# A change to a kernel

A Trainium2 kernel in raw Bass. Each change is traced through the code before it is run; then its result is given, and at the end why.

## The inputs

From the reference program:

~~~python
D_MODEL = 1024
BATCH = 1
SEQ = 512
DEPTH = 1
DEC_BATCH = 8
DEC_SEQ = 16
PAST_LEN = 512
CHUNK = 64
QBLOCK = 128
DA_HEADS = 4
DA_DV = D_MODEL // 2 // DA_HEADS
DA_DH = DA_DV // 2
DA_QK = DA_HEADS * 2 * DA_DH
DA_WIDTH = DA_HEADS * DA_DV
GDN_HEADS = 4
GDN_DV = D_MODEL // 2 // GDN_HEADS
GDN_DK = GDN_DV
GDN_WIDTH = GDN_HEADS * GDN_DV
GDN_QKV = GDN_HEADS * (2 * GDN_DK + GDN_DV)
CONV_W = 4
IN_COLS = 2 * DA_QK + DA_WIDTH + GDN_QKV + 2 * GDN_HEADS + GDN_WIDTH
MIX_WIDTH = DA_WIDTH + GDN_WIDTH
X_HEADS = 4
X_DH = D_MODEL // X_HEADS
N_MEM = 256
N_GROUPS = 4
E_PER_GROUP = 8
N_EXPERTS = N_GROUPS * E_PER_GROUP
TOP_K = 2
D_EXPERT = 256
NORM_EPS = 1e-6
NEG_INF = -1e30
kernel_name = 'hybrid_diffattn_gdn_hmoe_stream_step'
~~~

The reference program's inputs, by name, type and shape:

~~~text
x_prompt: float32 [1, 512, 1024]
x_sample: float32 [8, 16, 1024]
cache_diff_k: float32 [1, 8, 512, 4, 128]
cache_diff_v: float32 [1, 8, 512, 4, 128]
state_gdn_conv: float32 [1, 8, 3, 1536]
state_gdn: float32 [1, 8, 4, 128, 128]
cache_mem_k: float32 [1, 8, 256, 4, 256]
cache_mem_v: float32 [1, 8, 256, 4, 256]
mem_prompt: float32 [1, 256, 1024]
g_mix: float32 [1, 1024]
w_in: float32 [1, 1024, 3592]
lam_q1: float32 [1, 64]
lam_k1: float32 [1, 64]
lam_q2: float32 [1, 64]
lam_k2: float32 [1, 64]
g_subln: float32 [1, 128]
conv_w: float32 [1, 4, 1536]
a_log: float32 [1, 4]
dt_bias: float32 [1, 4]
g_gdn_out: float32 [1, 128]
w_out: float32 [1, 1024, 1024]
g_cross: float32 [1, 1024]
g_mem: float32 [1, 1024]
w_ck: float32 [1, 1024, 1024]
w_cv: float32 [1, 1024, 1024]
w_cq: float32 [1, 1024, 1024]
w_co: float32 [1, 1024, 1024]
g_ffn: float32 [1, 1024]
w_grp: float32 [1, 1024, 4]
b_grp: float32 [1, 4]
w_rt: float32 [1, 1024, 32]
b_rt: float32 [1, 32]
w_gate: float32 [1, 32, 1024, 256]
w_up: float32 [1, 32, 1024, 256]
w_down: float32 [1, 32, 256, 1024]
g_final: float32 [1024]
~~~

## The kernel

This version passes the check below. Parts that the changes do not touch are left out, as marked.

~~~python
from contextlib import ExitStack
import numpy as np
import concourse.bass as bass
from concourse import mybir
F32 = mybir.dt.float32
U32 = mybir.dt.uint32
ALU = mybir.AluOpType
ACT = mybir.ActivationFunctionType
AX = mybir.AxisListType
P = 128
D = 1024
KC = D // P
NT = 5
NTP = 4
SEQ = 512
NB = 8
TB = 16
H = 4
MEM = 256
CONV = 4
NG, NE, TOPK = 4, 32, 2
EPG = NE // NG
CAP = 64
NPAIR = TOPK * NT * P
MAXMORE = NPAIR // CAP
# ... lines 26 to 32 stand in the diff
GW = 3 + SEQ + NB * (TB + 3)
GS = 3 + SEQ
def constant_columns():
    p = np.arange(P)[:, None]
    f = np.arange(P)[None, :]
    same = p // TB == f // TB
    cols = {}
    cols["ident"] = (p == f) * 1.0
    cols["minus_half"] = np.full((P, 8), -0.5)
    cols["ones"] = np.ones((P, P))
    cols["cum_p"] = (p <= f) * 1.0
    cols["cum_s"] = ((p <= f) & same) * 1.0
    cols["low_p"] = np.where(f < p, 0.0, -BIG)
    cols["low_s"] = np.where((f < p) & same, 0.0, -BIG)
    cols["up_p"] = np.where(f >= p, 0.0, -BIG)
    cols["up_s"] = np.where((f >= p) & same, 0.0, -BIG)
    cols["blk16"] = same * 1.0
    for s in (32, 64, 128):
        cols[f"lev{s}"] = ((p // s == f // s) & (p // (s // 2) > f // (s // 2))) * 1.0
    cols["stream_off"] = np.repeat(np.where(np.arange(NB)[:, None] == f // TB, 0.0, -BIG).reshape(1, -1), P, 0)
    cols["stream_row"] = (p // TB == np.arange(NB)[None, :]) * 1.0
    row = np.arange(P)
    h, m, q = row // 32, (row // 16) % 2, row % 16
    cols["pick"] = (h * 16 + q)[:, None] == np.arange(64)[None, :]
    cols["map0"] = (m == 0)[:, None]
    cols["map1"] = (m == 1)[:, None]
    cols["capacities"] = np.repeat(CAP * np.arange(1, NT * P // CAP)[None] * 1.0, P, 0)
    cols["minus_one"] = np.full((P, 1), -1.0)
    cols["qk_scale"] = np.repeat(np.array([[P] * 4 + [1.0] * 4]), P, 0)
    cols["group_less"] = np.repeat(np.arange(4.0)[None] - 4.0, P, 0)
    cols["group_of"] = np.repeat((np.arange(NE) // EPG)[None] - 4.0, P, 0)
    cols["iota32"] = np.repeat(np.arange(NE)[None] * 1.0, P, 0)
    cols["more"] = np.repeat(np.arange(NMORE)[None] * 1.0, P, 0)
    cols["more_slot0"] = np.repeat(CAP * np.arange(NMORE)[None] * 1.0, P, 0)
    pair = p + P * np.arange(TOPK * NT)[None, :]
    cols["pair_token"] = np.stack([pair - FAR, pair % (NT * P) - FAR], 2).reshape(P, -1)
    cols["place"] = np.repeat(np.arange(1, CAP + 1)[None] * 1.0, P, 0)
    cols["half_far"] = p // CAP + 2 * FAR
    return {k: np.asarray(v, np.float32) for k, v in cols.items()}
CONST = constant_columns()
CONST_AT, _at = {}, 0
for _k, _v in CONST.items():
    CONST_AT[_k] = (_at, _v.shape[1])
    _at += _v.shape[1]
NCONST = _at
class Steps:
    def __init__(self, sem, name, names):
        self.groups = []
        self.of = {}
        for i, group in enumerate(names.split("|")):
            group = group.split()
            self.groups.append([sem(f"{name}{i or ''}"), len(group), 0])
            for k, step in enumerate(group):
                assert step not in self.of
                self.of[step] = (i, k)
# ... lines 88 to 90 left out
    def __getitem__(self, name):
        return self.groups[self.of[name][0]][0]
    def after(self, it, name):
        i, k = self.of[name]
        n = self.groups[i][1]
        return it * n + (k + 1 + 2 * n)
    def step(self, name):
        i, k = self.of[name]
        group = self.groups[i]
        assert group[2] % group[1] == k, (name, k, group)
        group[2] += 1
        return group[0]
def weight_jobs():
    own = lambda what: [(what, t, 0) for t in range(NT)]
    wide = lambda what, n: [(what, m, c) for m in range(n) for c in range(2)]
    project = (
        [("dq", m, c) for m in range(4) for c in range(2)] + own("dk") + own("dv")
        + [("conv", m, c) for m in range(12) for c in range(2)] + [("gab", 0, c) for c in range(2)] + own("gz")
# ... lines 109 to 111 left out
    return {"project": project, "mix": mix, "memory": memory, "cq": wide("cq", KC),
            "co": [("co", t, n) for n in range(2) for t in range(NTP)] + [("co", NTP, n) for n in range(2)]}
JOBS = weight_jobs()
ORDER = [job for group in ("project", "mix", "memory", "cq", "co") for job in JOBS[group]]
JOB_BANK = [7 if job[0] == "mix" and job[1] < NTP else n % (2 if job[0] in ("conv", "gz", "gab") else 4)
            for n, job in enumerate(ORDER)]
# ... lines 118 to 124 left out
MIX_JOBS = [n for n, job in enumerate(ORDER) if job[0] == "mix" and job[1] < NTP]
MEM_JOBS = [n for n, job in enumerate(ORDER) if job[0] in ("mk", "mv")]
CO_JOBS = [n for n, job in enumerate(ORDER) if job[0] == "co"]
LAST_OF = {job[0]: n for n, job in enumerate(ORDER)}
UNIT = {}
for _n, _u in enumerate(
    ["dq", "dk", "dv", "conv0", "conv1", "conv2", "gz"] + [f"da{b}" for b in range(NB)]
# ... lines 132 to 134 left out
WSLOT = 6 * D
def unit_of(job):
    what, a, b = job
    if what == "conv":
        return UNIT[f"conv{a // 4}"]
# ... lines 140 to 144 left out
GDN_ACT = "sq0 sq1 EG eg qT D DT Mt M2 M2t M4 M4t M8 T0 T1 T2 w osq | mix"
# ... lines 146 to 150 left out
def build_encoder_step(nc, a):
    ctx = ExitStack()
    with ctx:
# ... lines 154 to 160 left out
        x_buf = sb("x", [P, NT * D])
        x = x_buf[:, :].rearrange("p (t d) -> p t d", t=NT)
        act_a = sb("act_a", [P, KC, NT * P])
        act_b = sb("act_b", [P, KC * NT * P])
        attn = sb("attn", [P, 3 * NT * 512])
        conv = sb("conv", [P, 12 * GW])
        gz = sb("gz", [P, NT, 512])
        W = sb("W", [P, 2, WSLOT])
        scr = sb("scr", [P, 3, D])
        small = sb("small", [P, 768])
        by_row = sb("by_row", [P, 4 * KC + 12 * CONV])
        gains = by_row[:, 0:4 * KC].rearrange("p (i c) -> p i c", i=4)
        convw = by_row[:, 4 * KC:].rearrange("p (m j) -> p m j", m=12)
        gdn_g = sb("gdn_g", [P, 2 * 128])
        w_gab = sb("w_gab", [P, KC, 8])
        def C(name, h=None):
            at, n = CONST_AT[name]
            v = const[:, at:at + n]
            return v if h is None else v.unsqueeze(1).to_broadcast([P, h, n])
        free = [0]
        def little(n):
            free[0] += n
            assert free[0] <= 768
# ... lines 184 to 188 left out
        dk_tok = act_b[:, 0:2560].rearrange("p (t c) -> p t c", t=NT)
        cv = conv[:, :].rearrange("p (m c) -> p m c", m=12)
# ... lines 191 to 200 left out
        s_job = sem("jobs_computed")
# ... lines 202 to 226 left out
        def norm_act_tile(act, k, t, src, sem_, value):
# ... lines 228 to 235 left out
            nc.scalar.activation(scr[:, 2, :], src, ACT.Square, accum_out=ssq[k][:, t:t + 1]).then_inc(s.step(f"sq{t}"), 1)
        def norm_pool_tile(pool, k, t):
# ... lines 238 to 242 left out
            nc.gpsimd.tensor_scalar(rstd[k][:, c], ssq[k][:, c], 1.0 / D, EPS, ALU.mult, ALU.add).then_inc(s.step(f"ms{t}"), 1)
            pool.wait_ge(s[f"ms{t}"], s.after(0, f"ms{t}"))
            nc.gpsimd.tensor_tensor(rstd[k][:, c], rstd[k][:, c], C("minus_half")[:, 0:1], ALU.pow).then_inc(s.step(f"rn{t}"), 1)
        def norm_dve_rows(dve, k, t, src):
# ... lines 247 to 254 left out
            nc.vector.tensor_scalar(scr[:, t % 2, :], src, rstd[k][:, t:t + 1], None, ALU.mult).then_inc(s.step(f"xn{t}"), 1)
        def norm_dve_out(dve, k, t, gain, dst):
            for i, ab in enumerate("ab"):
                dve.wait_ge(n_pe[k][f"tr{t}{ab}"], n_pe[k].after(0, f"tr{t}{ab}"))
                o = dst[:, 4 * i:4 * i + 4, t * P:(t + 1) * P]
                g = gain[:, 4 * i:4 * i + 4].unsqueeze(2).to_broadcast([P, 4, P])
                nc.vector.tensor_tensor(o, quarters(bank[4 + 2 * (t % 2) + i]), g, ALU.mult).then_inc(n_dve[k].step(f"ev{t}{ab}"), 1)
        def norm_pe_tile(pe, k, t):
# ... lines 263 to 266 left out
            for i, ab in enumerate("ab"):
# ... lines 268 to 271 left out
                for c in range(4):
                    q = 4 * i + c
                    mm = nc.tensor.transpose(quarters(bank[4 + 2 * (t % 2) + i])[:, c, :], scr[:, t % 2, q * P:(q + 1) * P], ident)
                mm.then_inc(s.step(f"tr{t}{ab}"), 1)
        def norm_dve(dve, k, src, gain, dst):
            n = NORMS[k]
            for t in range(n - 1):
                norm_dve_rows(dve, k, t, src(t))
                if t >= 1:
                    norm_dve_out(dve, k, t - 1, gain, dst)
            norm_dve_out(dve, k, n - 2, gain, dst)
            norm_dve_rows(dve, k, n - 1, src(n - 1))
            norm_dve_out(dve, k, n - 1, gain, dst)
        def x_tile(t):
            return x[:, t, :]
        def slot(n):
            return W[:, n % 2, 0:4096].rearrange("p (c n) -> p c n", c=KC)
        spare = [W[:, 0, 4096:], W[:, 1, 4096:]]
        s_co = [sem(f"w_co_loaded{n}") for n in range(2)]
        def co_chunk(n, c):
            return spare[c // 4][:, 512 * (c % 4):512 * (c % 4) + 512] if n == 0 else conv[:, 512 * c:512 * c + 512]
        def run_jobs(pe, names, src, between=None, only=None, chunks=range(KC)):
            at = -1
            for n, job in enumerate(ORDER):
                what, ja, jb = job
                if what not in names or (only is not None and n not in only):
# ... lines 298 to 305 left out
                if unit is not None and first and chunks[0] == 0:
                    pe.wait_ge(s_w[unit % 2], 16 * W_COUNT[unit])
                m = bank_before(n)
                if m is not None and chunks[0] == 0:
                    pe.wait_ge(taken(m), taken_count(m))
                out = bank[JOB_BANK[n]]
                for c in chunks:
                    if what == "gab":
                        cols = slice(0, 512) if jb == 0 else slice(512, 640)
                        mm = nc.tensor.matmul(out[0:8, 0:cols.stop - cols.start], w_gab[:, c, :], src[:, c, cols],
                                              start=c == 0, stop=c == KC - 1)
                    elif what in ("dq", "conv", "cq"):
                        cols = slice(0, 512) if jb == 0 else slice(512, 640)
                        m = ja % 4
                        mm = nc.tensor.matmul(out[:, 0:cols.stop - cols.start], slot(unit)[:, c, m * P:(m + 1) * P],
                                              src[:, c, cols], start=c == 0, stop=c == KC - 1)
                    else:
                        w = co_chunk(jb, c) if what == "co" else slot(unit)[:, c, :]
                        mm = nc.tensor.matmul(out[:, :], src[:, c, ja * P:(ja + 1) * P], w, start=c == 0, stop=c == KC - 1)
                        if c == KC - 1:
                            mm.then_inc(s_job, 1)
                    if between is not None:
                        between(at, c)
                if what in ("dq", "conv", "cq", "gab") and chunks[-1] == KC - 1:
                    mm.then_inc(s_job, 1)
        gabT = act_b[0:8, 4480:4480 + NT * P]
        gab = bank[3][:, 0:8 * NT]
        def take_jobs(me, eng, names, dst, between=None, only=None):
            at = -1
            for n, job in enumerate(ORDER):
                if job[0] not in names or evacuator(n) != me or (only is not None and n not in only):
                    continue
                at += 1
                if between is not None:
                    between(at)
                eng.wait_ge(s_job, n + 1)
                for i, (o, b, scale) in enumerate(dst(job, bank[JOB_BANK[n]])):
# ... lines 343 to 351 left out
        def project_dst(job, b):
# ... lines 353 to 357 left out
            if what == "conv":
# ... lines 359 to 364 left out
            return [({"dk": dk_tok, "dv": dv, "gz": gz}[what][:, ja, :], b[:, :], 1.0)]
# ... lines 366 to 370 left out
        LAST_JOB = {unit_of(job): n for n, job in enumerate(ORDER)}
        def load_weight(eng, name, src, cols):
# ... lines 373 to 376 left out
            if n - 2 in LAST_JOB:
                eng.wait_ge(s_job, LAST_JOB[n - 2] + 1)
            eng.dma_start(slot(n), src.rearrange("(c p) n -> p c n", p=P)[:, :, cols]).then_inc(s_w[n % 2], 16)
# ... lines 380 to 390 left out
        hist = act_b[0:NB * 3, 2560:4096]
        tails = act_b[:, 4096:4096 + 12 * 27].rearrange("p (m c) -> p m c", m=12)
        tails_tok = act_b[0:27, 2560:4096]
# ... lines 394 to 399 left out
        def prep_sync_load(sp):
            for i, n in enumerate(("lam_q1", "lam_k1", "lam_q2", "lam_k2")):
# ... lines 402 to 508 left out
        c_act = steps("conv_silu", "silu0 silu3 silu6 silu9 gz")
        taps = scr[:, :, :].rearrange("p a b -> p (a b)")[:, 0:4 * NY].rearrange("p (j c) -> p j c", j=CONV)
        def conv_act_one(act, m):
            for jb in range(2):
                n = ORDER.index(("conv", m, jb))
# ... lines 514 to 522 left out
        def conv_pool_one(pool, m):
            for jb in range(2):
                n = ORDER.index(("conv", m, jb))
# ... lines 526 to 534 left out
        def gate_act(act):
            act.wait_ge(taken(LAST_OF["gz"]), taken_count(LAST_OF["gz"]))
            act.wait_ge(taken(LAST_OF["gz"] - 1), taken_count(LAST_OF["gz"] - 1))
            nc.scalar.activation(gz[:, :, :], gz[:, :, :], ACT.Silu).then_inc(c_act.step("gz"), 1)
# ... lines 539 to 546 left out
        osq, on = x_buf[:, 3072:3584], x_buf[:, 3584:4096]
# ... lines 548 to 559 left out
        def beside(u):
            if u < 12:
                return [ORDER.index(("conv", u, jb)) for jb in range(2)]
            return [ORDER.index(("gab", 0, c)) for c in range(2)] if u == 12 else [ORDER.index(("gz", u - 13, 0))]
        def da_pe(pe):
            d_pe.arm(pe)
            o_pe.arm(pe)
            for u in range(UN + 2):
# ... lines 568 to 580 left out
                run_jobs(pe, ("conv", "gz", "gab"), act_a, None, beside(u)[:1])
# ... lines 582 to 591 left out
                run_jobs(pe, ("conv", "gz", "gab"), act_a, None, beside(u)[1:])
# ... lines 593 to 600 left out
        def da_dve(dve):
            d_dve.arm(dve)
            o_dve.arm(dve)
            for u in range(UN + 2):
# ... lines 605 to 628 left out
                take_jobs("dve", dve, ("conv", "gz", "gab"), project_dst, None, beside(u))
        def head_norm_dve(dve, s, s_act, s_pool, t, b, gain, osq, on, part=None):
# ... lines 631 to 635 left out
                nc.vector.tensor_tensor(h4(on), h4(b[:, :]), b4(oss), ALU.mult).then_inc(s.step("on"), 1)
# ... lines 637 to 643 left out
        def da_act(act):
# ... lines 645 to 647 left out
            for u in range(UN + 2):
# ... lines 649 to 660 left out
                take_jobs("act", act, ("conv", "gz", "gab"), project_dst, None, beside(u)[:1])
# ... lines 662 to 669 left out
                take_jobs("act", act, ("conv", "gz", "gab"), project_dst, None, beside(u)[1:])
# ... lines 671 to 678 left out
            act.wait_ge(s_job, len(JOBS["project"]))
# ... lines 680 to 700 left out
        s_KT = act_b[:, 0:2048]
        da_oT = act_b[:, 4608:5120].rearrange("p (h t) -> p h t", h=H)
# ... lines 703 to 707 left out
        def kv_slot(first_unit, k, cross):
            w = W[:, (first_unit + k) % 2, 0:4096]
            n = 2 if cross else 4
            return (w[:, 0:2048].rearrange("p (m c) -> p m c", m=n), w[:, 2048:4096].rearrange("p (m c) -> p m c", m=n))
        def streams_sync(sp, first_unit, ck, cvv, s_pe, part=None):
            def one(b, k):
                if isinstance(b, int):
                    sp.wait_ge(s_job, LAST_JOB[first_unit + b - 2] + 1)
# ... lines 716 to 718 left out
                def src(c):
                    v = c[0][b] if isinstance(b, int) else c[0][bass.ds(b, 1)].rearrange("o t h c -> (o t) h c")
                    return v.rearrange("(t p) h c -> p t (h c)", p=P)
                sp.dma_start(kk, src(ck)).then_inc(s_kv[k], 16)
                sp.dma_start(vv, src(cvv)).then_inc(s_kv[k], 16)
# ... lines 724 to 726 left out
            if part != 0:
                with sp.Fori(1, NB // 2) as i:
                    one(sp.snap(2 * i), 0)
                    one(sp.snap(2 * i + 1), 1)
        def das_pe_stage(pe, b, k, stage):
# ... lines 732 to 759 left out
            elif stage == 6:
                pe.wait_ge(das_dve["pT"], das_dve.after(b, "pT"))
                for c in range(5):
                    for h in range(H):
                        v = vv[:, c, h * P:(h + 1) * P] if c < 4 else sv_[:, h * P:(h + 1) * P]
                        mm = nc.tensor.matmul(bank[6][32 * h:32 * h + 32, 0:P], s_aT[:, 64 * c + 16 * h:64 * c + 16 * h + 32], v,
                                              start=c == 0, stop=c == 4, skip_group_check=True)
# ... lines 767 to 860 left out
        gs_act, gs_pe, gs_dve, gs_pool = (steps("gdn_s_" + e, n) for e, n in (
            ("act", "sq0 sq1 EG eg qT D DT Mt M2 M2t M4 M4t M8 w osq | mix"),
# ... lines 863 to 873 left out
        scr_ = scr[:, :, :].rearrange("p a b -> p (a b)")
# ... lines 875 to 877 left out
        state = act_b[:, 4096:4608]
        states = act_b[:, 0:4096].rearrange("p (h b v) -> p h b v", h=H, b=NB)
# ... lines 880 to 890 left out
        def turn4(pe, out, src):
            for h in range(H):
                mm = nc.tensor.transpose(quarters(out)[:, h, :], h4(src)[:, h, :], ident)
            return mm
        BESIDE = [0, 1, 2, 3, 4, 5, 6, 7, 15, 16, 17, 18, 19, 20, 21, 22]
        mix_out = conv[:, 0:NTP * D].rearrange("p (t d) -> p t d", t=NTP)
# ... lines 897 to 906 left out
        def gdn_pe_tile(pe, t, sample, side, before):
# ... lines 908 to 933 left out
            if before:
# ... lines 935 to 958 left out
            if not sample:
                for l in range(3):
# ... lines 961 to 968 left out
                    pe.wait_ge(sd[f"W{l}"], sd.after(t, f"W{l}"))
# ... lines 970 to 975 left out
        def gdn_pe_prompt(pe):
            g_pe.arm(pe)
            das_pe.arm(pe)
            def tile(t, before):
                def side(i):
                    das_pe_stage(pe, 2 * t + i // STAGES, i // STAGES, i % STAGES)
                gdn_pe_tile(pe, t, False, side, before)
# ... lines 983 to 1032 left out
        def gdn_act_out(act, s, sp_, t, dst):
            act.wait_ge(sp_["oT"], sp_.after(t, "oT"))
            nc.scalar.copy(dst, quarters(bank[3])).then_inc(s.step("mix"), 1)
        def gdn_act_tile(act, t, sample, side, before):
# ... lines 1037 to 1049 left out
            nc.scalar.activation(SD, SD, ACT.Exp).then_inc(s.step("D"), 1)
# ... lines 1051 to 1055 left out
            for n in ("sq2", "sq4"):
# ... lines 1057 to 1060 left out
                if n == "sq2" and before:
# ... lines 1062 to 1087 left out
        def gdn_act(act):
# ... lines 1089 to 1091 left out
            def tile(t, before):
                gdn_act_tile(act, t, False, lambda i: das_act_stage(act, 2 * t + i // STAGES, i % STAGES), before)
# ... lines 1094 to 1105 left out
        def gdn_pool(pool):
# ... lines 1107 to 1131 left out
            for i in range(3):
                src = cv[:, 4 * i:4 * i + 4, GS:GW].rearrange("p m (b c) -> p m b c", b=NB)[:, :, :, 0:TB]
                ins = nc.gpsimd.tensor_copy(stage[:, 4 * i:4 * i + 4, :].rearrange("p m (b c) -> p m b c", b=NB), src)
# ... lines 1135 to 1140 left out
        def gdn_dve_out(dve, t, sample, part):
# ... lines 1142 to 1154 left out
            else:
                dve.wait_ge(s["og"], s.after(t, "og"))
                gate = gz[:, NT - 1, :] if sample else gz[:, bass.ds(t, 1), :].rearrange("p o c -> p (o c)")
                tt(gon, gon, gate, ALU.mult).then_inc(s.step("oz"), 1)
        def gdn_dve_tile(dve, t, sample, side, before):
# ... lines 1160 to 1170 left out
            if before:
# ... lines 1172 to 1190 left out
            if before:
                gdn_dve_out(dve, at - 1, False, 1)
            side(2)
            dve.wait_ge(sa["D"], sa.after(t, "D"))
# ... lines 1195 to 1200 left out
            if before:
# ... lines 1202 to 1235 left out
            if not sample:
                for l in range(3):
# ... lines 1238 to 1241 left out
                    nc.vector.tensor_copy(Wb, bank[1][:, :]).then_inc(s.step(f"W{l}"), 1)
# ... lines 1243 to 1294 left out
        def gdn_dve(dve):
# ... lines 1296 to 1300 left out
            def tile(t, before):
                gdn_dve_tile(dve, t, False, lambda i: das_dve_stage(dve, 2 * t + i // STAGES, i % STAGES), before)
# ... lines 1303 to 1309 left out
        mem_rows = conv[:, 4096:6144].rearrange("p (t d) -> p t d", t=2)
        mem_act = spare[1].rearrange("p (c t) -> p c t", c=KC)
        mk_tok = conv[:, 0:2048].rearrange("p (t d) -> p t d", t=2)
        mkT = conv[:, 2048:4096].rearrange("p (c m) -> p c m", c=KC)
        mv = conv[:, 4096:6144].rearrange("p (t d) -> p t d", t=2)
# ... lines 1315 to 1333 left out
        xq = act_b[:, :].rearrange("p (c t) -> p c t", c=KC)
# ... lines 1335 to 1337 left out
        xP = [gz[:, 2 * i:2 * i + 2, :].rearrange("p a b -> p (a b)") for i in range(2)]
        xPT = [scr[:, i, :] for i in range(2)]
# ... lines 1340 to 1419 left out
        xs_dve = steps("x_stream_dve", "q f1 f3 mx r pn pT")
        xs_act = steps("x_stream_act", "f0 f2 p pv o")
        xs_zero = steps("x_stream_zero", "q")
        c_KT = attn[:, 0:2048].rearrange("p (c m) -> p c m", c=KC)
# ... lines 1424 to 1426 left out
        def xs_pe_stage(pe, b, k, stage):
            kk, vv = kv_slot(UNIT["x0"], k, True)
            if stage < 4:
# ... lines 1430 to 1435 left out
                elif f == 3:
                    pe.wait_ge(xs_dve["f1"], xs_dve.after(b, "f1"))
                for i in range(4):
                    src = kk[:, i % 2, (2 * f + i // 2) * P:(2 * f + i // 2 + 1) * P]
                    mm = nc.tensor.transpose(quarters(bank[6 + f % 2])[:, i, :], src, ident)
                mm.then_inc(xs_pe.step(f"f{f}"), 1)
            elif stage == 4:
                pe.wait_ge(xs_dve["f3"], xs_dve.after(b, "f3"))
                pe.wait_ge(xs_act["f2"], xs_act.after(b, "f2"))
                for c in range(2):
                    for h in range(H):
                        mm = nc.tensor.matmul(bank[7][32 * h:32 * h + 32, 0:MEM], c_q[:, 2 * h + c, :], c_KT[:, 2 * h + c, :],
                                              start=c == 0, stop=c == 1, skip_group_check=True)
                mm.then_inc(xs_pe.step("sc"), 1)
            elif stage == 5:
                pe.wait_ge(xs_dve["pn"], xs_dve.after(b, "pn"))
# ... lines 1452 to 1454 left out
            elif stage == 6:
                pe.wait_ge(xs_dve["pT"], xs_dve.after(b, "pT"))
                for m in range(2):
                    for h in range(H):
                        mm = nc.tensor.matmul(bank[7][32 * h:32 * h + 32, 0:MEM], c_aT[:, m * P + 32 * h:m * P + 32 * h + 32],
                                              vv[:, m, MEM * h:MEM * h + MEM], start=m == 0, stop=m == 1, skip_group_check=True)
# ... lines 1461 to 1466 left out
        def xs_act_stage(act, b, stage):
# ... lines 1468 to 1471 left out
            elif stage == 4:
                act.wait_ge(xs_dve["mx"], xs_dve.after(b, "mx"))
# ... lines 1474 to 1477 left out
            elif stage == 7:
                act.wait_ge(xs_pe["oT"], xs_pe.after(b, "oT"))
                src = bank[6][:, 0:2 * P].rearrange("p (e h t) -> p e h t", e=2, h=H)
                dst = act_a[:, :, SEQ + b * TB:SEQ + (b + 1) * TB].rearrange("p (h e) t -> p e h t", h=H)
                for e in range(2):
                    ins = nc.scalar.copy(dst[:, e, :, :], src[:, e, :, 0:TB])
                ins.then_inc(xs_act.step("o"), 1)
        def xs_dve_stage(dve, b, stage):
            if stage == 0:
                dve.wait_ge(xs_pe["sc"], xs_pe.after(b - 1, "sc"))
                nc.vector.tensor_copy(c_q[:, :, 0:TB], xq[:, :, SEQ + b * TB:SEQ + (b + 1) * TB]).then_inc(xs_dve.step("q"), 1)
            elif stage in (1, 3):
                dve.wait_ge(xs_pe[f"f{stage}"], xs_pe.after(b, f"f{stage}"))
                nc.vector.tensor_copy(c_KT[:, 2 * stage:2 * stage + 2, :],
                                      bank[7][:, :].rearrange("p (c m) -> p c m", c=2)).then_inc(xs_dve.step(f"f{stage}"), 1)
            elif stage == 4:
                dve.wait_ge(xs_pe["sc"], xs_pe.after(b, "sc"))
                nc.vector.tensor_reduce(c_mx, bank[7][:, 0:MEM], AX.X, ALU.max, negate=True).then_inc(xs_dve.step("mx"), 1)
            elif stage == 5:
                dve.wait_ge(xs_act["p"], xs_act.after(b, "p"))
                nc.vector.reciprocal(c_sum, c_sum).then_inc(xs_dve.step("r"), 1)
                dve.wait_ge(xs_dve["r"], xs_dve.after(b, "r"))
                nc.vector.tensor_scalar(c_P, c_P, c_sum, None, ALU.mult).then_inc(xs_dve.step("pn"), 1)
            elif stage == 6:
                dve.wait_ge(xs_pe["pT"], xs_pe.after(b, "pT"))
                nc.vector.tensor_copy(c_aT, bank[6][:, 0:MEM]).then_inc(xs_dve.step("pT"), 1)
        h_row = conv[:, 4 * D:6 * D].rearrange("p (t d) -> p t d", t=2)
        gffn_row = conv[:, 6144:7168]
        w_route = conv[:, 7168:7168 + 64 * KC].rearrange("p (c n) -> p c n", c=KC)
        b_route = conv[:, 7168 + 64 * KC:7204 + 64 * KC]
# ... lines 1508 to 1537 left out
        assert at_r[0] <= 5120, at_r
# ... lines 1539 to 1546 left out
        e_pe = steps("moe_pe", "tr | gu | ht | d")
# ... lines 1548 to 1574 left out
        sample_act = act_b[:, 0:KC * P].rearrange("p (c t) -> p c t", c=KC)
        def ffn_turn_dve(dve, t, half="ab"):
# ... lines 1577 to 1579 left out
            for ab in half:
# ... lines 1581 to 1583 left out
                dst = act_a[:, 4 * i:4 * i + 4, t * P:(t + 1) * P] if t < NTP else sample_act[:, 4 * i:4 * i + 4, :]
                nc.vector.tensor_tensor(dst, quarters(bank[4 + i]), g,
                                        ALU.mult).then_inc(s.step(f"ev{t}{ab}"), 1)
        def logits_prompt_pe(pe):
            r_pe.arm(pe)
            e_pe.arm(pe)
# ... lines 1590 to 1592 left out
            pe.wait_ge(taken(CO_JOBS[6]), taken_count(CO_JOBS[6]))
            for c in range(KC):
                for b in range(2):
                    mm = nc.tensor.matmul(bank[1][64 * b:64 * b + 64, 0:2 * P], w_route[:, c, :], act_a[:, c, 2 * P * b:2 * P * b + 2 * P],
                                          start=c == 0, stop=c == KC - 1, skip_group_check=True)
            mm.then_inc(r_pe.step("lgp"), 1)
        def logits_prompt_turn_pe(pe):
            pe.wait_ge(r_act["lgp"], r_act.after(0, "lgp"))
            pe.wait_ge(taken(CO_JOBS[7]), taken_count(CO_JOBS[7]))
# ... lines 1602 to 1610 left out
        def first_table(pe, i, start, stop):
            for b in range(2):
                mm = nc.tensor.matmul(bank[7][CAP * b:CAP * b + CAP, 0:2 * NE], at_place[:, i, :],
                                      first_in[:, i, :, :].rearrange("p a n -> p (a n)"), start=start, stop=stop, skip_group_check=True)
            return mm
        def logits_sample_pe(pe, half):
            pe.wait_ge(n_dve["ffn"][f"ev{NT - 1}{half}"], n_dve["ffn"].after(0, f"ev{NT - 1}{half}"))
            pe.wait_ge(taken(CO_JOBS[8]), taken_count(CO_JOBS[8]))
            for c in range(4) if half == "a" else range(4, KC):
                mm = nc.tensor.matmul(bank[3][0:64, 0:P], w_route[:, c, :], sample_act[:, c, :], start=c == 0, stop=c == KC - 1)
# ... lines 1621 to 1637 left out
        def route_more_pe(pe):
            pe.wait_ge(r_dve["mi"], r_dve.after(0, "mi"))
            for i in range(2 * NT):
                for b in range(2):
                    mm = nc.tensor.matmul(bank[7][CAP * b:CAP * b + CAP, 0:2 * NMORE], at_place[:, i, :],
                                          more_in[:, i, :, :].rearrange("p a n -> p (a n)"),
                                          start=i == 0, stop=i == 2 * NT - 1, skip_group_check=True)
# ... lines 1645 to 1662 left out
            def after(name):
                dve.wait_ge(r_dve[name + z], r_dve.after(0, name + z))
# ... lines 1665 to 1696 left out
        def first_in_dve(dve, T, n):
            of = first_in.rearrange("p (k t) a n -> p k t a n", k=2)
            pt = C("pair_token").rearrange("p (k t a) -> p k t a", k=2, t=NT)
            for v in range(2):
                ins = nc.vector.tensor_tensor(of[:, :, T, v, :], oh_all[:, :, T, :],
# ... lines 1702 to 1828 left out
            dve.wait_ge(r_dve["w0"], r_dve.after(0, "w0"))
            nc.vector.reciprocal(w1, w1).then_inc(r_dve.step("w1a"), 1)
            dve.wait_ge(r_dve["w1a"], r_dve.after(0, "w1a"))
            tt(w1, w1, gsum, ALU.mult).then_inc(r_dve.step("w1"), 1)
            dve.wait_ge(r_dve["w1"], r_dve.after(0, "w1"))
            tt(w2, w1, ee, ALU.mult).then_inc(r_dve.step("w2"), 1)
        def route_more_dve(dve):
            ts = nc.vector.tensor_scalar
            n1 = slice(NE, NBLK)
            dve.wait_ge(r_pe["more"], r_pe.after(0, "more"))
            table = bank[7][:, 0:2 * NMORE].rearrange("p (a n) -> p a n", a=2)
            ts(token_all[:, n1], table[:, 1, :], 2.0, C("half_far"), ALU.mult, ALU.add).then_inc(r_dve.step("token2"), 1)
            ts(pair_all[:, n1], table[:, 0, :], 2.0, C("half_far"), ALU.mult, ALU.add).then_inc(r_dve.step("pair2"), 1)
            dve.wait_ge(r_dve["pair2"], r_dve.after(0, "pair2"))
        def diag_dve(dve):
            dve.wait_ge(r_pe["more"], r_pe.after(0, "more"))
            dve.wait_ge(r_dve["w2"], r_dve.after(0, "w2"))
            for t in range(NT):
                ins = nc.vector.tensor_scalar(diag[:, t, :], ident, w2[:, t:t + 1], None, ALU.mult)
            ins.then_inc(r_dve.step("dg"), 1)
        h_rows = a["h_rows"].rearrange("(t h) c -> t (h c)", h=2)
        pair_rows = a["pair_rows"].rearrange("(t h) c -> t (h c)", h=2)
        rows_dve = steps("ffn_rows_dve", " ".join(f"h{t}" for t in range(NT)))
        def ffn_row_dve(dve, t):
            if t == 0:
                rows_dve.arm(dve)
                dve.wait_ge(s_route, 64)
            if t >= 2:
                dve.wait_ge(s_rows[t % 2], 16 * (t // 2))
            dve.wait_ge(n_pool["ffn"][f"rn{t}"], n_pool["ffn"].after(0, f"rn{t}"))
            by_chunk = lambda v: v.rearrange("q (p c) -> q c p", c=KC)
            nc.vector.scalar_tensor_tensor(h_row[:, t % 2, :].rearrange("q (c p) -> q c p", c=KC), by_chunk(x[:, t, :]),
                                           rstd["ffn"][:, t:t + 1], by_chunk(gffn_row), ALU.mult,
                                           ALU.mult).then_inc(rows_dve.step(f"h{t}"), 1)
        def ffn_rows_pool(pool):
            for t in range(NT):
                norm_pool_tile(pool, "ffn", t)
                pool.wait_ge(rows_dve[f"h{t}"], rows_dve.after(0, f"h{t}"))
                pool.dma_start(h_rows[t * P:(t + 1) * P, :], h_row[:, t % 2, :]).then_inc(s_rows[t % 2], 16)
            for k in range(2):
                pool.wait_ge(s_rows[k], H_ROWS[k])
        a_flat = act_a[:, :, :].rearrange("p c t -> p (c t)")
        xg = [a_flat[:, 0:512], a_flat[:, 512:1024], attn[:, 6144:6656], attn[:, 6656:7168]]
        xgT = [act_b[:, 512 * i:512 * i + 512].rearrange("p (i h s) -> p i h s", i=4, h=2) for i in range(2)]
        sgate = [act_b[:, 1024 + 128 * i:1152 + 128 * i] for i in range(2)]
# ... lines 1874 to 1883 stand in the diff
        s_down = [sem(f"down_loaded{k}") for k in range(SLOTS)]
        s_xg = [sem(f"tokens_gathered{k}") for k in range(4)]
        s_go = sem("indirect_dma_may_go")
        def rounds(eng):
            eng.wait_ge(r_dve["tabn"], r_dve.after(0, "tabn"))
            return eng.value_load(table_u[0:1, 0:1], min_val=1, max_val=MAXMORE // 2)
# ... lines 1890 to 1919 stand in the diff
                    load_down(e - 1, (e - 1) % SLOTS, e - 1 - SLOTS)
            load_down(NE - 1, (NE - 1) % SLOTS, NE - 1 - SLOTS)
            n = rounds(sp)
            with sp.Fori(0, n) as i:
# ... lines 1924 to 1930 stand in the diff
                                         bounds_check=2 * NT * P - 1, oob_is_err=False).then_inc(s_xg[b], 16)
            pool.wait_ge(r_dve["token"], r_dve.after(0, "token"))
            for j in range(4):
                gather(j, j)
            for j in range(NE):
                if j < NE - 2:
                    pool.wait_ge(e_pe["tr"], e_pe.after(j, "tr"))
                    if j == NE - 4:
                        pool.wait_ge(r_dve["pair2"], r_dve.after(0, "pair2"))
                    gather(j + 4, j % 4)
                if j == 0:
                    pool.wait_ge(r_dve["pair"], r_dve.after(0, "pair"))
                pool.wait_ge(e_dve["y"], e_dve.after(j, "y"))
                pool.indirect_dma_start(a["pair_rows"], bass.IndirectOffsetOnAxis(pair_all[:, j:j + 1], 0), yb[j % 2], None,
                                         bounds_check=2 * NPAIR - 1, oob_is_err=False).then_inc(s_rows[j % 2], 16)
            n = rounds(pool)
            with pool.Fori(0, n) as i:
                for k in range(2):
                    j = pool.snap(2 * i + (NE + k))
                    pool.wait_ge(e_dve["ix"], e_dve.after(pool.snap(2 * i + k), "ix"))
                    pool.sem_inc(s_go, 1)
                    pool.indirect_dma_start(xg[k], None, a["h_rows"], bass.IndirectOffsetOnAxis(token_col[k], 0),
                                             bounds_check=2 * NT * P - 1, oob_is_err=False).then_inc(s_xg[k], 16)
                    pool.wait_ge(e_dve["y"], e_dve.after(j, "y"))
                    pool.wait_ge(e_dve["pc"], e_dve.after(pool.snap(2 * i + (k + 1)), "pc"))
                    pool.sem_inc(s_go, 1)
                    pool.indirect_dma_start(a["pair_rows"], bass.IndirectOffsetOnAxis(pair_col[k], 0), yb[k], None,
                                             bounds_check=2 * NPAIR - 1, oob_is_err=False).then_inc(s_rows[k], 16)
        def moe_pe(pe):
            def turn(j, k, b, count):
                pe.wait_ge(s_xg[b], count)
                pe.wait_ge(e_act["xt"], e_act.after(j - 2, "xt"))
                for c in range(4):
                    mm = nc.tensor.transpose(quarters(bank[k])[:, c, :], xg[b][:, c * P:(c + 1) * P], ident)
                mm.then_inc(e_pe.step("tr"), 1)
            def gate_up(j, k, s, count):
                pe.wait_ge(e_act["xt"], e_act.after(j, "xt"))
                pe.wait_ge(e_dve["h"], e_dve.after(j - 2, "h"))
                pe.wait_ge(s_gu[s], count)
# ... lines 1970 to 1976 stand in the diff
                pe.wait_ge(e_dve["hT"], e_dve.after(j - 1, "hT"))
                nc.tensor.transpose(bank[6][:, 0:P], hrow[k], ident).then_inc(e_pe.step("ht"), 1)
            def down(j, k, s, count):
                pe.wait_ge(e_dve["hT"], e_dve.after(j, "hT"))
                pe.wait_ge(e_dve["y"], e_dve.after(j - 2, "y"))
                pe.wait_ge(s_down[s], count)
# ... lines 1983 to 1996 stand in the diff
            n = rounds(pe)
# ... lines 1998 to 2008 stand in the diff
                act.wait_ge(e_pe["tr"], e_pe.after(j, "tr"))
                act.wait_ge(e_pe["gu"], e_pe.after(j - 2, "gu"))
                nc.scalar.copy(xgT[k].rearrange("p i h s -> p (i h s)"), bank[k][:, :]).then_inc(e_act.step("xt"), 1)
            def gate(j, k):
                act.wait_ge(e_pe["gu"], e_pe.after(j, "gu"))
                act.wait_ge(e_dve["h"], e_dve.after(j - 2, "h"))
                nc.scalar.activation(sgate[k], bank[2 + k][:, 0:P], ACT.Silu).then_inc(e_act.step("silu"), 1)
            turned(0, 0)
            for j in range(NE):
                gate(j, j % 2)
                turned(j + 1, (j + 1) % 2)
                if j == 2:
                    route_late_act(act)
            n = rounds(act)
            with act.Fori(0, n) as i:
                for k in range(2):
                    j = act.snap(2 * i + (NE + k))
                    gate(j, k)
                    turned(j + 1, 1 - k)
        def moe_dve(dve):
            def hidden(j, k):
                dve.wait_ge(e_act["silu"], e_act.after(j, "silu"))
                dve.wait_ge(e_pe["ht"], e_pe.after(j - 2, "ht"))
                nc.vector.tensor_tensor(hrow[k], bank[2 + k][:, P:2 * P], sgate[k], ALU.mult).then_inc(e_dve.step("h"), 1)
            def hidden_turned(j, k):
                dve.wait_ge(e_pe["ht"], e_pe.after(j, "ht"))
                dve.wait_ge(e_pe["d"], e_pe.after(j - 2, "d"))
                nc.vector.tensor_copy(hT[k], bank[6][:, 0:P]).then_inc(e_dve.step("hT"), 1)
            def result(j, k, count, table=None):
                dve.wait_ge(s_rows[k], count)
                if table is not None:
                    nc.vector.tensor_copy(pair_col[k], table).then_inc(e_dve.step("pc"), 1)
                dve.wait_ge(e_pe["d"], e_pe.after(j, "d"))
                nc.vector.tensor_copy(yb[k], bank[4 + k][:, :]).then_inc(e_dve.step("y"), 1)
            for j in range(NE):
                hidden(j, j % 2)
                if j:
                    result(j - 1, (j - 1) % 2, H_ROWS[(j - 1) % 2] + 16 * ((j - 1) // 2))
                hidden_turned(j, j % 2)
                if j == 1:
                    route_blocks_dve(dve)
                elif j == 2:
                    route_rounds_dve(dve)
                elif j == 3:
# ... lines 2053 to 2059 left out
            with dve.Fori(0, n) as i:
                for k in range(2):
                    j = dve.snap(2 * i + (NE + k))
                    dve.wait_ge(e_pe["tr"], e_pe.after(j, "tr"))
                    nc.vector.tensor_copy(token_col[k], token_all[:, bass.ds(dve.snap(2 * i + (NE + k + 2)), 1)]).then_inc(e_dve.step("ix"), 1)
                    hidden(j, k)
                    last = dve.snap(2 * i + (NE + k - 1))
                    result(last, 1 - k, i * 16 + (H_ROWS[1 - k] + 8 * NE - 16 + 16 * k), pair_all[:, bass.ds(last, 1)])
                    hidden_turned(j, k)
            last = dve.snap(2 * n + (NE - 1))
            result(last, 1, n * 16 + (H_ROWS[1] + 8 * NE - 16), pair_all[:, bass.ds(last, 1)])
        Wf = W[:, :, :].rearrange("p a b -> p (a b)")
# ... lines 2072 to 2074 left out
        s_gfin = sem("g_final_loaded")
# ... lines 2076 to 2082 left out
        def final_pool(pool):
# ... lines 2084 to 2086 left out
            for k in range(2):
                pool.wait_ge(s_xg[k], n * 16 + (16 + 4 * NE))
            pool.wait_ge(e_pe["d"], e_pe.after(NE - 1, "d"))
# ... lines 2090 to 2094 left out
            for t in range(NT):
                c = slice(t, t + 1)
                pool.wait_ge(f_act["sq"], f_act.after(t, "sq"))
                nc.gpsimd.tensor_scalar(rstd_f[:, c], ss_f[:, c], 1.0 / D, EPS, ALU.mult, ALU.add).then_inc(f_pool.step("ms"), 1)
# ... lines 2099 to 2102 left out
        def final_pe(pe):
            f_pe.arm(pe)
            n = rounds(pe)
            pe.wait_ge(e_dve["y"], e_dve.after(pe.snap(2 * n + (NE - 1)), "y"))
            pe.wait_ge(e_act["xt"], e_act.after(pe.snap(2 * n + NE), "xt"))
# ... lines 2108 to 2137 left out
        def final_act(act):
            f_act.arm(act)
            for t in range(NT):
                act.wait_ge(f_dve["x2"], f_dve.after(t, "x2"))
                nc.scalar.activation(scr[:, 2, :], x[:, t, :], ACT.Square, accum_out=ss_f[:, t:t + 1]).then_inc(f_act.step("sq"), 1)
                act.wait_ge(f_act["sq"], f_act.after(t, "sq"))
        def final_sync(sp):
            sp.wait_ge(e_pe["d"], e_pe.after(NE - 1, "d"))
# ... lines 2146 to 2149 left out
            for t in range(NT):
                sp.wait_ge(f2_dve["y"], f2_dve.after(t, "y"))
                dst = a["y_prompt"][0][t * P:(t + 1) * P, :] if t < NTP else a["y_sample"].rearrange("b t d -> (b t) d")
                sp.dma_start(dst, x[:, t, :]).then_inc(s_store, 16)
            sp.wait_ge(s_store, 16 * NT)
        def store(eng, dst, src):
            n_out[0] += 16
            eng.dma_start(dst, src).then_inc(s_out, 16)
# ... lines 2158 to 2172 left out
        def _(sp):
# ... lines 2174 to 2185 left out
            for i in range(3):
                load_weight(sp, f"conv{i}", w_in, cols(3 + i))
            load_weight(sp, "gz", w_in, slice(3080, 3592))
            for t in range(NT):
                for what, src, out in (("dk", dk_tok, "new_diff_k"), ("dv", dv, "new_diff_v")):
                    sp.wait_ge(taken(ORDER.index((what, t, 0))), taken_count(ORDER.index((what, t, 0))))
                    dst = (a[out + "_p"][0, 0].rearrange("t h c -> t (h c)")[t * P:(t + 1) * P] if t < NTP
                           else a[out + "_s"][0].rearrange("b t h c -> (b t) (h c)"))
                    store(sp, dst, src[:, t, :])
# ... lines 2195 to 2211 left out
            for i, n in enumerate(("w_ck", "w_cv", "w_cq")):
# ... lines 2213 to 2232 left out
            sp.dma_start(conv[:, 0:4096].rearrange("p (c n) -> p c n", n=512), w_co[:, :, cols(1)]).then_inc(s_co[1], 16)
# ... lines 2234 to 2239 left out
        def _(pe):
# ... lines 2241 to 2246 left out
            run_jobs(pe, ("dq",), act_a, None, [0], range(4, KC))
# ... lines 2248 to 2274 left out
            for i, n in enumerate(CO_JOBS):
# ... lines 2276 to 2282 left out
            first, last = CO_JOBS[NB:]
# ... lines 2284 to 2303 left out
        def _(act):
# ... lines 2305 to 2319 left out
            act.wait_ge(c_act["gz"], c_act.after(0, "gz"))
# ... lines 2321 to 2348 left out
        def _(dve):
# ... lines 2350 to 2361 left out
            dve.wait_ge(c_act["gz"], c_act.after(0, "gz"))
# ... lines 2363 to 2380 left out
            xs_dve.arm(dve)
# ... lines 2382 to 2384 left out
            for i, n in enumerate(CO_JOBS):
# ... lines 2386 to 2423 left out
SCRATCH = {"h_rows": ((2 * NT * P, D // 2), F32), "pair_rows": ((2 * NPAIR, D // 2), F32)}
OUTPUTS = [
    ("y_prompt", (1, SEQ, D)), ("y_sample", (NB, TB, D)),
# ... lines 2427 to 2432 left out
def kernel(**inputs):
# ... lines 2434 to 2440 left out
    gains = [arrays[n][0].reshape(KC, P).T for n in ("g_mix", "g_mem", "g_cross", "g_ffn")]
# ... lines 2442 to 2453 left out
~~~

## The check

Each version is built for the chip and then run in the instruction-level simulator with its race detector on. The run must end, and the outputs must be finite and agree with the reference within bounds. A version can fail by a data race, a semaphore race, a deadlock, NaN or inf, wrong values, a read of memory that it has not written, or a refusal by the build. The simulator fills memory that was never written with NaN and refuses most reads of bytes that still belong to an earlier tile.

## Change 1, to the kernel above

~~~diff
--- before.py
+++ after.py
@@ -26,7 +26,7 @@
 NMORE = MAXMORE + 4
 NBLK = NE + NMORE
 FAR = 4096
-SLOTS = 4
+SLOTS = 5
 EPS = 1e-6
 BIG = 1.0e30
 LAM_INIT = 0.8 - 0.6
@@ -1874,10 +1874,17 @@
         hrow = [act_b[:, 1280 + 128 * i:1408 + 128 * i] for i in range(2)]
         hT = [act_b[:, 1536 + 128 * i:1664 + 128 * i] for i in range(2)]
         yb = [act_b[:, 1792 + 512 * i:2304 + 512 * i] for i in range(2)]
-        gu_at = [W[:, 0, 0:4096], W[:, 1, 0:4096], conv[:, 0:4096], a_flat[:, 1024:5120]]
-        down_at = [W[:, 0, 4096:], W[:, 1, 4096:], gz[:, 0:4, :].rearrange("p t c -> p (t c)"), scr[:, 0:2, :].rearrange("p t c -> p (t c)")]
-        w_gu = [v.rearrange("p (m c f) -> p m c f", m=2, c=KC) for v in gu_at]
-        w_down = [v.rearrange("p (f d) -> p f d", f=2) for v in down_at]
+        gu_at = [conv[:, 0:4096], a_flat[:, 1024:5120], W[:, 0, 0:4096], W[:, 1, 0:4096]]
+        gu_halves = [conv[:, 4096:6144], act_b[:, 2816:4864]]
+        down_at = [gz[:, 0:4, :].rearrange("p t c -> p (t c)"), scr[:, 0:2, :].rearrange("p t c -> p (t c)"), W[:, 0, 4096:], W[:, 1, 4096:]]
+        w_gu = [[v.rearrange("p (m c f) -> p m c f", m=2, c=KC)[:, :, 4 * i:4 * i + 4, :] for i in range(2)] for v in gu_at]
+        w_gu.append([v.rearrange("p (m c f) -> p m c f", m=2, c=4) for v in gu_halves])
+        w_down = [[v[:, D * f:D * f + D] for f in range(2)] for v in down_at] + [[conv[:, 6144:7168], scr[:, 2, :]]]
+        MORE_SLOT = [(NE - 2 + k) % SLOTS for k in range(2)]
+        LOADS = len(range(MORE_SLOT[0], NE, SLOTS))
+        assert LOADS == len(range(MORE_SLOT[1], NE, SLOTS)) and 4 not in MORE_SLOT
+        GU_DMAS = [2, 2, 2, 2, 4]
+        DOWN_DMAS = [1, 1, 1, 1, 2]
         e_act = steps("moe_act", "xt | silu")
         e_dve = steps("moe_dve", "ix | h | hT | y | pc")
         s_gu = [sem(f"gate_up_loaded{k}") for k in range(SLOTS)]
@@ -1890,30 +1897,45 @@
         def moe_sync(sp):
             def of(name, e):
                 return a[name][0][e] if isinstance(e, int) else a[name][0][bass.ds(e, 1)].rearrange("o r c -> (o r) c")
-            def load_gu(e, s, before):
-                for m, name in enumerate(("w_gate", "w_up")):
-                    if before is not None and m == 0:
-                        sp.wait_ge(e_pe["gu"], e_pe.after(before, "gu"))
-                    sp.dma_start(w_gu[s][:, m, :, :].rearrange("p c f -> p (c f)"),
-                                 of(name, e).rearrange("(p c) f -> p (c f)", c=KC)).then_inc(s_gu[s], 16)
+            def load_gu(e, s, before, halves=(0, 1)):
+                if before is not None:
+                    sp.wait_ge(e_pe["gu"], e_pe.after(before, "gu"))
+                for i in halves if s == 4 else (None,):
+                    for m, name in enumerate(("w_gate", "w_up")):
+                        src = of(name, e).rearrange("(p c) f -> p (c f)", c=KC)
+                        if s == 4:
+                            dst, src = w_gu[s][i][:, m, :, :].rearrange("p c f -> p (c f)"), src[:, D * i:D * i + D]
+                        else:
+                            dst = gu_at[s][:, 2 * D * m:2 * D * m + 2 * D]
+                        sp.dma_start(dst, src).then_inc(s_gu[s], 16)
             def load_down(e, s, before):
                 if before is not None:
                     sp.wait_ge(e_pe["d"], e_pe.after(before, "d"))
-                sp.dma_start(w_down[s], of("w_down", e).rearrange("(f p) d -> p f d", p=P)).then_inc(s_down[s], 16)
+                if s == 4:
+                    for f in range(2):
+                        sp.dma_start(w_down[s][f], of("w_down", e)[f * P:f * P + P, :]).then_inc(s_down[s], 16)
+                else:
+                    sp.dma_start(down_at[s].rearrange("p (f d) -> p f d", f=2),
+                                 of("w_down", e).rearrange("(f p) d -> p f d", p=P)).then_inc(s_down[s], 16)
             def load(e, s, before):
                 load_gu(e, s, before)
                 load_down(e, s, before)
             sp.wait_ge(xs_pe["pv"], xs_pe.after(NB - 1, "pv"))
+            for e in range(2, 4):
+                load_gu(e, e, None)
+            for e in range(2):
+                load_down(e, e, None)
+            sp.wait_ge(xs_dve["q"], xs_dve.after(NB - 1, "q"))
+            load_gu(4, 4, None, (1,))
+            sp.wait_ge(s_job, CO_JOBS[-2] + 1)
+            for e in range(2, 4):
+                load_down(e, e, None)
+            sp.wait_ge(s_job, CO_JOBS[-1] + 1)
             for e in range(2):
                 load_gu(e, e, None)
-            for e in range(2, 4):
-                load_down(e, e, None)
-            sp.wait_ge(s_job, CO_JOBS[-2] + 1)
-            for e in range(2):
-                load_down(e, e, None)
-            sp.wait_ge(s_job, CO_JOBS[-1] + 1)
-            for e in range(2, 4):
-                load_gu(e, e, None)
+            sp.wait_ge(s_xg[0], 16)
+            load_gu(4, 4, None, (0,))
+            load_down(4, 4, None)
             for e in range(SLOTS, NE):
                 load_gu(e, e % SLOTS, e - SLOTS)
                 if e > SLOTS:
@@ -1924,7 +1946,7 @@
                 for k in range(2):
                     at = sp.snap(2 * i + (k + 1))
                     e = sp.value_load(table_u[0:1, bass.ds(at, 1)], min_val=0, max_val=NE - 1)
-                    load(e, 2 + k, sp.snap(2 * i + (NE + k - 2)))
+                    load(e, MORE_SLOT[k], sp.snap(2 * i + (NE + k - 2)))
         def moe_pool(pool):
             def gather(j, b):
                 pool.indirect_dma_start(xg[b], None, a["h_rows"], bass.IndirectOffsetOnAxis(token_all[:, j:j + 1], 0),
@@ -1970,7 +1992,7 @@
                 for c in range(KC):
                     for f in range(2):
                         mm = nc.tensor.matmul(bank[2 + k][CAP * f:CAP * f + CAP, 0:2 * P], xgT[k][:, c % 4, c // 4, :],
-                                              w_gu[s][:, :, c, f * P:(f + 1) * P], start=c == 0, stop=c == KC - 1, skip_group_check=True)
+                                              w_gu[s][c // 4][:, :, c % 4, f * P:(f + 1) * P], start=c == 0, stop=c == KC - 1, skip_group_check=True)
                 mm.then_inc(e_pe.step("gu"), 1)
             def turn_h(j, k):
                 pe.wait_ge(e_dve["h"], e_dve.after(j, "h"))
@@ -1983,14 +2005,14 @@
                 for f in range(2):
                     for g in range(2):
                         mm = nc.tensor.matmul(bank[4 + k][CAP * g:CAP * g + CAP, :], hT[k][:, CAP * f:CAP * f + CAP],
-                                              w_down[s][:, f, 512 * g:512 * g + 512], start=f == 0, stop=f == 1, skip_group_check=True)
+                                              w_down[s][f][:, 512 * g:512 * g + 512], start=f == 0, stop=f == 1, skip_group_check=True)
                 mm.then_inc(e_pe.step("d"), 1)
             turn(0, 0, 0, 16)
             for j in range(NE):
-                gate_up(j, j % 2, j % SLOTS, 32 * (j // SLOTS + 1))
+                gate_up(j, j % 2, j % SLOTS, 16 * GU_DMAS[j % SLOTS] * (j // SLOTS + 1))
                 turn(j + 1, (j + 1) % 2, (j + 1) % 4, 16 * ((j + 1) // 4 + 1))
                 if j:
-                    down(j - 1, (j - 1) % 2, (j - 1) % SLOTS, 16 * ((j - 1) // SLOTS + 1))
+                    down(j - 1, (j - 1) % 2, (j - 1) % SLOTS, 16 * DOWN_DMAS[(j - 1) % SLOTS] * ((j - 1) // SLOTS + 1))
                 turn_h(j, j % 2)
                 if j == 4:
                     route_more_pe(pe)
@@ -1998,11 +2020,11 @@
             with pe.Fori(0, n) as i:
                 for k in range(2):
                     j = pe.snap(2 * i + (NE + k))
-                    gate_up(j, k, 2 + k, i * 32 + (8 * NE + 32))
+                    gate_up(j, k, MORE_SLOT[k], i * 32 + 32 * (LOADS + 1))
                     turn(j + 1, 1 - k, 1 - k, i * 16 + (4 * NE + 16 + 16 * k))
-                    down(pe.snap(2 * i + (NE + k - 1)), 1 - k, 3 - k, i * 16 + (4 * NE + 16 * k))
+                    down(pe.snap(2 * i + (NE + k - 1)), 1 - k, MORE_SLOT[1 - k], i * 16 + 16 * (LOADS + k))
                     turn_h(j, k)
-            down(pe.snap(2 * n + (NE - 1)), 1, 3, n * 16 + 4 * NE)
+            down(pe.snap(2 * n + (NE - 1)), 1, MORE_SLOT[1], n * 16 + 16 * LOADS)
         def moe_act(act):
             e_act.arm(act)
             def turned(j, k):
~~~

### Trace

1. The diff, hunk by hunk.
- `SLOTS = 5`: one more expert weight slot, so one more semaphore in each of `s_gu` and `s_down`.
- Slot tables: slots 0 and 1 become conv/gz and a_flat/scr[0:2]; slots 2 and 3 become the two halves of W; slot 4 is `conv[:, 4096:6144]` + `act_b[:, 2816:4864]` for gate/up and `conv[:, 6144:7168]` + `scr[:, 2, :]` for down. `MORE_SLOT`, `LOADS`, `GU_DMAS` and `DOWN_DMAS` are new.
- `moe_sync`: new load helpers and prologue, with waits on `xs_dve["q"]` and `s_xg[0]`.
- Dynamic loads use `MORE_SLOT[k]`.
- PE: `w_gu[s][c // 4]`, `w_down[s][f]`, and new wait counts.

2. Constants. NE = 32, so `MORE_SLOT` = [30 % 5, 31 % 5] = [0, 1]. `range(0, 32, 5)` has 7 members (0..30), and `range(1, 32, 5)` has 7 (1..31). LOADS = 7, slot 4 is not in MORE_SLOT, and the assert holds.

3. Shapes. For slots 0 to 3 a 4096-column view splits into m=2, c=8, f=256. `gu_at[s][:, 2 * D * m:2 * D * m + 2 * D]` is 2048 columns, exactly one m. The two views cut c at 4, and PE reads `[c // 4][:, :, c % 4, ...]`, so c=5 reads view 1, index 1, which is chunk 5.
For slot 4 each half is m=2, c=4, f=256, or 2048 columns. The source is [128, 2048] cut at `D * i`, holding c = 4i..4i+3, and the destination is 1024 columns per m. They match.
Down: `(f p) d` with f=2; `[f * P:f * P + P, :]` gives [128, 1024] for each destination. `v[:, D * f:D * f + D]` addresses the same columns that the `p (f d)` load fills. The gate/up moving operand stays [128, 2, 128], and partitions come from dim 0.

4. Static wait counts. s_gu slots 0..3 get two DMAs, 32 per load. j=0: 32; j=17 (slot 2, fourth load): 32*4; j=31 (slot 1): 32*7. Slot 4 gets 2 halves times 2 names = 64: j=4 waits 64, j=29 waits 64*6, and loads 4,9,14,19,24,29 are six. The first slot-4 load is split, half 1 early and half 0 late; does PE start on the first two? It waits 64, which only all four DMAs reach, as the Trainium skill requires of DMA completion counts.
Down: d(4) waits 16*2*1 against two DMAs; d(29) waits 32*6; d(30) waits 16*7. These agree.

5. Dynamic rounds. i=0, k=0: j=32, slot 0, wait 0+32*8 = 256, which is seven static loads plus one. k=1: j=33, slot 1, 256. i=1: 288, the ninth load.
Down at i=0, k=0 is block 31, slot 1, 16*7; k=1 is block 32, slot 0, 16*8; i=1, k=0 is block 33, slot 1, 16*8. The closing one, with n=1, is block 33, slot 1, 16+112 = 128. All match.
SP overwrites slot 0 for j=32 after `gu` of 30 and `d` of 30, the last users of that slot. The dynamic `e` never meets `s == 4`, so the slicing of that branch is not reached with a register.

6. Steady SP loop. e=5 waits gu(0). e=6 waits gu(1), then loads down 5 after d(0). A middle trip: e=17 waits gu(12), and down 16 waits d(11). The last: e=31 waits gu(26), down 30 waits d(25), then down 31 waits d(26). PE reaches d(j-1) after gu(j). gu(6) needs load 6, issued once gu(1) is done; no cycle appears. Down 4 is in the prologue, matching the first loop trip's skipped `load_down`.

7. Prologue on reused addresses. After `xs_pe["pv"]`, gu 2 and 3 go to W columns 0:4096, and down 0 and 1 to gz and scr[0:2]. The removed lines put their gu 0,1 and down 2,3 at those bytes after the same wait. After `CO_JOBS[-2] + 1`, the W upper parts are filled: `spare`, the n=0 co weights, whose last reader is that job. After `CO_JOBS[-1] + 1`, conv[0:4096] (n=1 co weights, last read there) and a_flat[1024:5120] are filled. The byte/wait pairing is unchanged; only slot numbers moved.

8. act_b[2816:4864]. Neighbours: `yb[1]` ends at 2816, and `sample_act` is 0:1024. The remaining tenant is `xq`, all of act_b. Who reads it last? `xs_dve_stage` stage 0, step "q" of b=7, and the SP waits for exactly that before `load_gu(4, 4, None, (1,))`. The prompt's reads of xq sit in left-out lines; c_q of b=7 follows sc(6) on PE. That they precede sc(6) or pv(7) on PE cannot be read from a printed line, though the co jobs that consume the attention result follow them. Routing buffers under `at_r` are also placed in left-out lines; printed sizes (first_in 640, at_place 640, more_in 480, diag 640, oh_all 320) sum to 2720, more than the 2304 columns from 2816 to 5120, so without aliasing they do not fit there.

9. conv[4096:6144] is `h_row`, and conv[6144:7168] is `gffn_row`. Writers and readers: DVE step h0..h4, then Pool DMAs to `h_rows` with `s_rows`. Could slot 4 overwrite them early? `ffn_rows_pool` waits `s_rows[k]` at `H_ROWS[k]`. Gather 0 reads the finished h_rows, and SP waits `s_xg[0]` at 16. So all h_row reads and all gffn_row reads precede. w_route starts at 7168, beyond the range.

10. scr[:, 2, :] is the output of the ffn `Square`. rstd for every tile follows each sq, and h4 waits `rn4`, so the same gather-0 chain orders all five squares first. Afterwards `final_act` writes scr[2] again, after `x2`. The final Pool path waits for d(NE-1), and d(29), the last slot-4 reader, is earlier on PE. Ordered.

11. The wait `sp.wait_ge(s_xg[0], 16)`: can gather 4 also satisfy it? Gather 4 is issued only after `e_pe["tr"]` of block 0, which waits for the full 16 of gather 0. Its increments come strictly later, so gather 0 always meets the value. Can it deadlock? Gather 0 needs routing, not any SP load issued after this point; `turn(0)` precedes gate_up(0), whose loads are already queued.

12. The finish: Wf is W. `final_pool` and `final_sync` wait d(NE-1). W is now slots 2 and 3, last experts 27 and 28, both before d(31) on PE. The rounds use conv, a_flat, gz and scr[0:2], not W. So the swap of slot order keeps W free there, as a W-based MORE_SLOT would not.

13. Weighing. Counts, shapes and slot reuse close. The riskiest new access is the early DMA into act_b[2816:4864], closed for its printed last reader by `sp.wait_ge(xs_dve["q"], xs_dve.after(NB - 1, "q"))`; the residual risk is a hidden tenant of those bytes. No fault follows from the printed lines, so the forecast is a pass.

Verdict before the run: it passes the check (chance of passing: 80 in 100).

### Result

The version passed the check.

## Why change 1 passed

A near version failed with a data race:

~~~text
RaceCondition: Single-core race (core 0)
WRITE(sb_W) without proper synchronization with prior op WRITE(sb_W) that updates down_loaded1 to 128, but this WRITE only waited on down_loaded1 >= 112. Both are SDMA packets (numbered per (queue, engine) ring, over the whole run, in the order their producers registered them): prior is packets on HWDGE queue of SP (qSPDynamicHW) engines 0,1,2,3,4,5,6,7,8,9,10,11,12,13,14,15 (#219 on engine 0); current is packets on HWDGE queue of SP (qSPDynamicHW) engines 0,1,2,3,4,5,6,7,8,9,10,11,12,13,14,15 (#220 on engine 0): same ring (engine 0), but no packet from #219 up to (not including) #220 carries  [cut]
[cut]
~~~

From that version to this one:

~~~diff
--- before.py
+++ after.py
@@ -1875,7 +1875,7 @@
         hT = [act_b[:, 1536 + 128 * i:1664 + 128 * i] for i in range(2)]
         yb = [act_b[:, 1792 + 512 * i:2304 + 512 * i] for i in range(2)]
-        gu_at = [W[:, 0, 0:4096], W[:, 1, 0:4096], conv[:, 0:4096], a_flat[:, 1024:5120]]
+        gu_at = [conv[:, 0:4096], a_flat[:, 1024:5120], W[:, 0, 0:4096], W[:, 1, 0:4096]]
         gu_halves = [conv[:, 4096:6144], act_b[:, 2816:4864]]
-        down_at = [W[:, 0, 4096:], W[:, 1, 4096:], gz[:, 0:4, :].rearrange("p t c -> p (t c)"), scr[:, 0:2, :].rearrange("p t c -> p (t c)")]
+        down_at = [gz[:, 0:4, :].rearrange("p t c -> p (t c)"), scr[:, 0:2, :].rearrange("p t c -> p (t c)"), W[:, 0, 4096:], W[:, 1, 4096:]]
         w_gu = [[v.rearrange("p (m c f) -> p m c f", m=2, c=KC)[:, :, 4 * i:4 * i + 4, :] for i in range(2)] for v in gu_at]
         w_gu.append([v.rearrange("p (m c f) -> p m c f", m=2, c=4) for v in gu_halves])
@@ -1922,15 +1922,15 @@
                 load_down(e, s, before)
             sp.wait_ge(xs_pe["pv"], xs_pe.after(NB - 1, "pv"))
+            for e in range(2, 4):
+                load_gu(e, e, None)
             for e in range(2):
-                load_gu(e, e, None)
-            for e in range(2, 4):
                 load_down(e, e, None)
             sp.wait_ge(xs_dve["q"], xs_dve.after(NB - 1, "q"))
             load_gu(4, 4, None, (1,))
             sp.wait_ge(s_job, CO_JOBS[-2] + 1)
-            for e in range(2):
+            for e in range(2, 4):
                 load_down(e, e, None)
             sp.wait_ge(s_job, CO_JOBS[-1] + 1)
-            for e in range(2, 4):
+            for e in range(2):
                 load_gu(e, e, None)
             sp.wait_ge(s_xg[0], 16)
~~~

The fragile place is the end of the kernel, where `Wf` makes all of `W` a buffer for the final stage. The SP starts there after `sp.wait_ge(e_pe["d"], e_pe.after(NE - 1, "d"))`, that is d(31), which does not cover the extra rounds.

`MORE_SLOT` is [0, 1], so the rounds load only slots 0 and 1. The new `gu_at` and `down_at` put these in conv, a_flat, gz and `scr[:, 0:2]`. Slots 2 and 3 are `W`; their last experts, 27 and 28, are used on PE before d(31).

In the near version, slots 0 and 1 were the halves of `W`. Slot 1 gets seven static down loads, 16*7 = 112, which d(31) waits for; the first round's load raises `down_loaded1` to 128. The message shows a write to `sb_W` knowing only 112 while the write that makes 128 is unordered. The second writer is likely the final load into `Wf`; its line is left out.

Both are on one SP ring, but the Trainium skill says two DMAs on one queue are not ordered without the completion semaphore. The original kernel was safe in the same way: its rounds used `2 + k`, outside `W`. The reordered prologue follows the renumbering, keeping each load behind the wait for its bytes. The rule comes from the skill page and the message.

On a chip. No chip run of this version is shown, and a pass in the simulator leaves that open.

The trace in hindsight. The forecast was right. Step 12 decided it: rounds use slots 0 and 1, now outside `W`, and it says a "W-based MORE_SLOT would not" keep `W` free, which is the near version's race. The recounts hold: 7 loads, 112 and 128, last experts 27 and 28, 2720 against 2304 columns.



Step 8 rested on left-out lines for the prompt's reads of xq and the routing buffers; the pass settles that doubt in the simulator only. Steps 9 and 10 also rest partly on unprinted norm and H_ROWS lines, and step 12 on the unprinted lines that load `Wf`.

To carry over. When weight slots are renumbered in a kernel whose extra rounds reuse some of them, check which buffers those rounds write against the wait that guards the next stage's DMA into the same buffer: a wait on the last static block, even on the same queue, does not cover the rounds.
